# A change to a kernel

A Trainium2 kernel in raw Bass. Each change is traced through the code before it is run; then its result is given, and at the end why.

## The inputs

From the reference program:

~~~python
D_MODEL = 1024
BATCH = 1
SEQ = 256
DEPTH = 2
N_A = DEPTH // 2
N_B = DEPTH - N_A
D_FF = 2816
LRU_WIDTH = D_MODEL
LRU_BLOCKS = 4
LRU_BW = LRU_WIDTH // LRU_BLOCKS
CONV_W = 4
LRU_C = 8.0
N_HEADS = 16
HEAD_DIM = 64
D_ATTN = N_HEADS * HEAD_DIM
Q_BLOCK = 128
EPS = 1e-6
GRID_W = 64
CTX_LEN = 256
FOUR_GROUPS = 4
FOUR_GC = D_MODEL // 8
FOUR_WIDTH = FOUR_GROUPS * FOUR_GC
NA_HEADS = 8
NA_HEAD_DIM = D_MODEL // 16
NA_WIDTH = NA_HEADS * NA_HEAD_DIM
NA_WIN_ROWS = 8
NA_WIN_COLS = 16
POOL_SIZES = (2, 4, 8, 16)
POOL_GC = D_MODEL // len(POOL_SIZES)
MLP_HIDDEN = 4 * D_MODEL
N_MOD = 6
RMS_EPS = 1e-6
N_EVEN = (DEPTH + 1) // 2
N_ODD = DEPTH // 2
_drawn_inputs = setup_inputs
def setup_inputs(seed=0):
    out = dict(first_inputs(seed))
    for name, value in second_inputs(seed + 1).items():
        if name != "x":
            out[name + "_2"] = value
    return out
def setup_inputs(seed=0):
    import zlib
    import numpy as np
    out = dict(_drawn_inputs(seed))
    spreads = {}
    factors = {'ffn1_norm': 8.0,
     'mix_norm': 4.568,
     'a_b_r': 8.0,
     'a_b_i': 8.0,
     'kv_norm': 5.112,
     'k_norm': 8.0,
     'q_norm': 8.0,
     'ffn2_norm': 8.0,
     'norm1_g_2': 7.466,
     'norm2_g_2': 14.7,
     'q_norm_g_2': 24.853,
     'k_norm_g_2': 8.0,
     'rpb_2': 64.0,
     'pool_scale_2': 28.168}
    for name, (base, spread) in spreads.items():
        noise = np.random.default_rng([zlib.crc32(name.encode()), seed]).standard_normal(out[name].shape)
        drawn = base * np.exp(spread * noise) if base else spread * noise
        out[name] = __import__('jax').numpy.asarray(drawn.astype(out[name].dtype))
    for name, factor in factors.items():
        out[name] = (out[name] * factor).astype(out[name].dtype)
    return out
~~~

## The kernel

This version passes the check below. Parts that the changes do not touch are left out, as marked.

~~~python
from contextlib import ExitStack
import numpy as np
from concourse import bass, mybir
F32 = mybir.dt.float32
F32R = mybir.dt.float32r
ALU = mybir.AluOpType
ACT = mybir.ActivationFunctionType
AX_X = mybir.AxisListType.X
P = 128
D = 1024
T = 256
NC = D // P
# ... lines 13 to 16 left out
CONV = 4
HD = 64
EPS = 1e-6
# ... lines 20 to 23 left out
AHEAD = 6
FFU = 4 * FFS + 2
MODG = 6
PHASES = [("ffn0", FFU), ("rec", 8), ("gate", 8), ("r", 2), ("i", 2), ("wout", 8), ("ffn1", FFU),
          ("k", 8), ("v", 8), ("ffn2", FFU), ("q", 8), ("wo", 8), ("ffn3", FFU),
          ("fq2", 8), ("k2", 4), ("v2", 4), ("four", 2), ("woe", 8), ("mlp0", 4 * MLS),
          ("pool", 2), ("mlp1", 4 * MLS)]
AT = {}
_n = 0
for _name, _count in PHASES:
    AT[_name] = _n
# ... lines 35 to 37 left out
SMALL = ["ffn1_0", "ffn1_1", "mix_0", "mix_1", "kv", "ffn2_0", "ffn2_1", "n1_0", "n1_1", "n2_0", "n2_1",
# ... lines 39 to 52 left out
OPS = {n: i for i, n in enumerate("ffn0 mix0 y ffn1 kv ffn2 mix1 att ffn3 even mixed mlp0 pooled mlp1".split())}
ACC = {n: i for i, n in enumerate("ffn0 rec gate r i wout ffn1 k v ffn2 q wo ffn3 fq2 k2 v2 woe mlp0 pool mlp1".split())}
RD = {n: i for i, n in enumerate("ffn0 rec gate wout ffn1 k v ffn2 q wo ffn3 fq2 k2 v2 woe mlp0 pool mlp1".split())}
NORMS = "start ffn0 wout ffn1 ctx ffn2 wo ffn3 woe mlp0 pool".split()
NRM = {n: i for i, n in enumerate(NORMS)}
# ... lines 58 to 60 left out
STEPS = {"ffn0": 0, "ffn1": FFS, "ffn2": 2 * FFS, "ffn3": 3 * FFS, "mlp0": 4 * FFS, "mlp1": 4 * FFS + MLS}
class Signals:
    def __init__(self, sem):
# ... lines 64 to 82 left out
        self.ms_ready = sem("ms_ready")
        self.root_ready = sem("root_ready")
# ... lines 85 to 156 left out
def build(nc, stream, x_in, ctx_in, small, consts, late, cnt, tab, out):
    with ExitStack() as es:
# ... lines 159 to 176 left out
        buf5 = sb("buf5", NC * (T + CONV - 1))
        psum = es.enter_context(nc.psum_tensor("psum", [P, 8, 512], F32))
# ... lines 179 to 188 left out
        pad = buf5[:, :].rearrange("p (k t) -> p k t", k=NC)
        t2, sil, h32 = buf5[:, 0:512], buf5[:, 512:768], buf5[:, 768:1280]
        mod_rows = buf5[0:4, 1280:1792]
        ms, root_t = nrm[:, 0:512], nrm[:, 512:1024]
        head_rs = buf5[:, 1536:2048]
# ... lines 194 to 213 left out
        S = Signals(sem)
# ... lines 215 to 235 left out
        def _(pool):
            gp = nc.gpsimd
            def sum_squares(n):
                for b in range(1, 4):
# ... lines 240 to 243 left out
                    gp.tensor_tensor(a, a, buf[4][:, half(b)], ALU.add).then_inc(S.pool_sum, 1)
                pool.wait_ge(S.pool_sum, 3 * n + 3)
                gp.tensor_tensor(buf[4][:, 0:T], buf[4][:, 0:T], buf[4][:, T:2 * T], ALU.add).then_inc(S.ssq_ready, 1)
            pool.wait_ge(S.hi_ready, 4)
            pool.dma_start(cst[:, CC["tri"]:], consts[:, CC["tri"]:]).then_inc(S.mixer_consts_in, 16)
            for n, name in enumerate(NORMS):
                if name == "ctx":
                    pool.dma_start(buf[3][:, :], ctx_in).then_inc(S.ctx_in, 16)
                if name == "woe":
                    pool.wait_ge(S.acc_ready, 4 * ACC["ffn3"] + 4)
                    pool.dma_start(buf5[:, 0:NLATE], late).then_inc(S.late_in, 16)
# ... lines 255 to 262 left out
        def _(act):
            sc = nc.scalar
            nxt = [0]
            def split_hi(c, i=0):
# ... lines 267 to 271 left out
                sc.activation(w_hi[:, u], raw[:, u], ACT.Copy).then_inc(S.hi_ready, 1)
            def pump_to(last):
                while nxt[0] <= min(last, UNITS - 1):
                    split_hi(nxt[0])
                    nxt[0] += 1
# ... lines 277 to 282 left out
            def square(n, src, b):
                if b == 0 and n:
                    act.wait_ge(S.ms_psum, n)
                sc.activation(buf[4][:, half(b)], src[:, half(b)], ACT.Square).then_inc(S.sq_ready, 1)
            def root(n):
                act.wait_ge(S.ms_ready, n + 1)
                sc.activation(root_t[:, 0:T], ms[:, 0:T], ACT.Sqrt).then_inc(S.root_ready, 1)
            def gain_operand(gain, name, norm=True, early=0):
                for b in range(4):
                    x_updated(name, b)
                    for k in (2 * b, 2 * b + 1):
                        sc.activation(u_hi[:, k, 0:T], x[:, k, :], ACT.Identity, scale=col(gain, k))\
                          .then_inc(S.operand_hi, 1)
                    if norm:
                        square(NRM[name], x_t, b)
                pump_to(early - 1)
                if norm:
                    root(NRM[name])
            def norm_only(name):
                for b in range(4):
                    x_updated(name, b)
                    square(NRM[name], x_t, b)
                root(NRM[name])
            def buffer_operand(src, ready, base=0):
                for b in range(4):
                    act.wait_ge(ready, base + b + 1)
                    sc.activation(u_hi[:, 2 * b:2 * b + 2, 0:T], ck(src)[:, 2 * b:2 * b + 2, :], ACT.Copy)\
                      .then_inc(S.operand_hi, 2)
            def swiglu(name):
                c0, h0, g0 = AT[name], STEPS[name], MODG * int(name[3])
                def copy_rows(g):
                    act.wait_ge(S.mod_rows, g + 1)
                    if not isinstance(g, int) or g:
                        act.wait_ge(S.mod_turned, g)
                    sc.activation(mod_rows, psum[0:4, 6, :], ACT.Copy).then_inc(S.mod_copied, 1)
                def hidden(j, par, c, i=0, n_units=4, rows=None):
                    act.wait_ge(S.up_scaled, h0 + j + 1)
                    sc.activation(sil, t2[:, 0:T], ACT.Silu).then_inc(S.gated, 1)
                    for n in range(min(n_units, 2)):
                        split_hi(c + n, i)
                    act.wait_ge(S.hid_f32, h0 + j + 1)
                    sc.activation(hid_hi[:, par, 0:T], h32[:, 0:T], ACT.Copy).then_inc(S.hid_hi_ready, 1)
                    if rows is not None:
                        copy_rows(rows)
                    for n in range(2, n_units):
                        split_hi(c + n, i)
                pump_to(c0 + AHEAD + 4)
                with act.Fori(0, (FFS - 2) // 4) as i:
                    for s in range(4):
                        hidden(4 * i + s, s % 2, c0 + 5 + 4 * s + AHEAD, 2 * i, rows=g0 + i if s == 1 else None)
                hidden(FFS - 2, 0, c0 + FFU - 5 + AHEAD)
                hidden(FFS - 1, 1, None, n_units=0, rows=g0 + MODG - 1)
                split_hi(c0 + FFU - 1 + AHEAD)
                nxt[0] = c0 + FFU + AHEAD
            def sqrelu(name):
                c0, h0 = AT[name], STEPS[name]
                assert nxt[0] == c0 + AHEAD
                def hidden(j, par):
                    act.wait_ge(S.hid_f32, h0 + j + 1)
                    sc.activation(hid_hi[:, par, :], h32, ACT.Copy).then_inc(S.hid_hi_ready, 1)
                pump_to(c0 + 1 + AHEAD)
                with act.Fori(0, (MLS - 2) // 2) as i:
                    for s in range(2):
                        c = c0 + 2 + 4 * s + AHEAD
# ... lines 347 to 351 left out
                nxt[0] = c0 + 4 * MLS - 6 + AHEAD
                pump_to(c0 + 4 * MLS - 5 + AHEAD)
                hidden(MLS - 2, 0)
                pump_to(c0 + 4 * MLS - 3 + AHEAD)
                hidden(MLS - 1, 1)
                pump_to(c0 + 4 * MLS - 1 + AHEAD)
            def head_norm(name, t, pieces, w):
                for b in range(pieces):
                    act.wait_ge(S.acc_read, 4 * RD["fq2" if name == "q2" else name] + b + 1 + (2 if name == "q2" else 0))
                    sc.activation(buf[4][:, half(b)], t[:, half(b)], ACT.Square).then_inc(S.head_sq, 1)
            def head_root(name, w):
                act.wait_ge(S.head_ms, HN[name] + 1)
                sc.activation(root_t[0:16, 0:w], ms[0:16, 0:w], ACT.Sqrt).then_inc(S.head_root, 1)
            act.wait_ge(S.params_in, 16)
            sc.activation(ty("cond", n=16), col("cond", n=16), ACT.Silu).then_inc(S.cond_silu, 1)
            act.wait_ge(S.cond_silu, 1)
            sc.activation(cond[:, :, 0:2], ty("cond", n=16).rearrange("p (k c) -> p k c", c=2), ACT.Copy).then_inc(S.cond_hi_ready, 1)
            act.wait_ge(S.lam_abs, 1)
            sc.activation(ty("e", n=NC), ty("negabs", n=NC), ACT.Exp).then_inc(S.lam_exp, 1)
            pump_to(1)
            for b in range(4):
                x_updated("start", b)
                for k in (2 * b, 2 * b + 1):
                    sc.activation(u_hi[:, k, 0:T], x[:, k, :], ACT.Identity, scale=col("ffn1_0", k))\
# ... lines 376 to 379 left out
            pump_to(AHEAD + 1)
            root(0)
            swiglu("ffn0")
            gain_operand("mix_0", "ffn0")
            pump_to(AT["rec"] + 7 + 3)
            xc = ck(buf[0])
            for b in range(4):
                act.wait_ge(S.acc_read, 4 * RD["rec"] + b + 1)
                for k in (2 * b, 2 * b + 1):
                    sc.activation(xc[:, k, :], pad[:, k, 0:T], ACT.Identity, bias=col("cb", k), scale=col("cw0", k))\
                      .then_inc(S.conv_first, 1)
            pump_to(AT["gate"] + 7)
            for b in range(4):
                act.wait_ge(S.conv_tap, NC * (CONV - 2) + 2 * b + 2)
                sc.activation(u_hi[:, 2 * b:2 * b + 2, T:2 * T], xc[:, 2 * b:2 * b + 2, :], ACT.Copy)\
                  .then_inc(S.xc_hi, 1)
            pump_to(AT["i"] + 1)
            for b in range(4):
                act.wait_ge(S.acc_read, 4 * RD["gate"] + b + 1)
                sc.activation(buf[1][:, half(b)], buf[1][:, half(b)], ACT.Gelu_apprx_tanh).then_inc(S.gelu_done, 1)
            r, ig, tn = ck(buf[2]), ck(buf[3]), ck(buf[4])
            for g, (dst, bias, name) in enumerate(((r, "br", "r"), (ig, "bi", "i"))):
                for k in range(NC):
                    act.wait_ge(S.acc_ready, 4 * ACC[name] + k // 2 + 1)
                    sc.activation(dst[:, k, :], bank2(4 * g + k // 2)[:, k % 2, :], ACT.Sigmoid, bias=col(bias, k))\
                      .then_inc(S.gates_read, 1)
            pump_to(AT["wout"] + 3)
            act.wait_ge(S.lam_ready, 2)
            act.wait_ge(S.ms_psum, NRM["ffn0"] + 1)
            act.wait_ge(S.gates_read, NC)
            for k in range(NC):
                sc.activation(tn[:, k, :], r[:, k, :], ACT.Tanh, scale=ty("sp8", k)).then_inc(S.lru_tanh, 1)
            act.wait_ge(S.lru_tanh, NC)
            for k in range(NC):
                sc.activation(r[:, k, :], r[:, k, :], ACT.Exp, scale=ty("nsp8", k)).then_inc(S.lru_decay, 1)
            for b in range(4):
                act.wait_ge(S.lru_m2, b + 1)
# ... lines 417 to 423 stand in the diff
            act.wait_ge(S.ms_psum, NRM["ffn1"] + 1)
            head_norm("k", buf[1], 4, T)
            head_root("k", T)
            pump_to(AT["ffn2"] + AHEAD - 1)
            act.wait_ge(S.acc_ready, 4 * ACC["v"] + 4)
            gain_operand("ffn1_1", "ffn1", norm=False)
            act.wait_ge(S.ctx_in, 16)
# ... lines 431 to 443 stand in the diff
            head_root("q", T)
            pump_to(AT["wo"] + 4)
            zs = [buf[3], buf[4]]
            sp_t = buf5
            n_att = 4 * STICK
            def decay_terms(g):
                act.wait_ge(S.z_masked, g + 1)
                if g:
                    act.wait_ge(S.cum_ready, g)
                sc.activation(sp_t[:, 0:n_att], zs[g % 2][:, 0:n_att], ACT.Abs).then_inc(S.z_abs, 1)
                act.wait_ge(S.z_abs, g + 1)
                sc.activation(sp_t[:, 0:n_att], sp_t[:, 0:n_att], ACT.Exp, scale=-1.0).then_inc(S.e_ready, 1)
                act.wait_ge(S.e_ready, g + 1)
                sc.activation(sp_t[:, 0:n_att], sp_t[:, 0:n_att], ACT.Ln, bias=1.0).then_inc(S.l_ready, 1)
            sc.preload_act_table_set("natural_log_exp_and_others")
            decay_terms(0)
            for g in range(4):
                if g < 3:
                    decay_terms(g + 1)
                act.wait_ge(S.w_arg, g + 1)
                sc.activation(zs[g % 2][:, 0:n_att], zs[g % 2][:, 0:n_att], ACT.Exp).then_inc(S.w_ready, 1)
# ... lines 465 to 471 stand in the diff
            buffer_operand(buf[3], S.full_ready, 0)
            pump_to(AT["k2"] + 2)
            act.wait_ge(S.ms_psum, NRM["ffn3"] + 1)
            head_norm("q2", buf[0][:, 1024:2048], 2, T)
            pump_to(AT["v2"] + 3)
            head_root("q2", T)
            act.wait_ge(S.head_sum, HN["q2"] + 1)
            head_norm("k2", buf[1], 4, 512)
            head_root("k2", 512)
            pump_to(AT["four"] + 1)
            for g in range(4):
                act.wait_ge(S.dft1, g + 1)
                if g >= 2:
                    act.wait_ge(S.dft2, g - 1)
                elif g == 0:
                    act.wait_ge(S.head_sum, HN["k2"] + 1)
                sc.activation(buf[4][:, 1024 + (g % 2) * 512:1536 + (g % 2) * 512], psum[:, 4 + g % 2, :], ACT.Copy)\
# ... lines 489 to 492 left out
                sc.activation(hid_hi[:, g % 2, 0:T], psum[:, 6, 0:T], ACT.Copy).then_inc(S.mixed_hi, 1)
                act.wait_ge(S.dft3, g + 1)
                sc.activation(u_hi[:, g, 0:T], psum[:, 7, 0:T], ACT.Copy).then_inc(S.operand_hi, 1)
            pump_to(AT["woe"] + 4)
            pt = [buf[0][:, 0:1024], buf5[:, 1024:2048]]
            def na_exp(n):
                act.wait_ge(S.na_max, n + 1)
                e = buf5[:, (n % 2) * 512:(n % 2) * 512 + 512]
                sc.activation(e, e, ACT.Exp, bias=ty("na", 4 * (n % 2) + 1), accum_out=ty("na", 4 * (n % 2) + 2))\
                  .then_inc(S.na_e, 1)
            def na_turn(n):
# ... lines 504 to 508 left out
                sc.activation(dst, psum[:, 2 + qt, :].rearrange("p (k q) -> p k q", k=4), ACT.Copy)\
                  .then_inc(S.na_tout, 1)
            def na_hi(m):
                act.wait_ge(S.na_o, 2 * m + 2)
                sc.activation(u_hi[:, 4 + m, 0:T], psum[:, 4 + m % 2, 0:T], ACT.Copy).then_inc(S.operand_hi, 1)
# ... lines 514 to 521 left out
            pump_to(AT["mlp0"] + AHEAD - 1)
# ... lines 523 to 526 left out
            for g in range(4):
                act.wait_ge(S.pooled, g + 1)
                sc.activation(u_hi[:, 2 * g:2 * g + 2, 0:T],
                              buf[g][:, 1088:1600].rearrange("p (k t) -> p k t", k=2), ACT.Copy)\
                  .then_inc(S.operand_hi, 2)
            pump_to(AT["mlp1"] + AHEAD - 1)
# ... lines 533 to 539 left out
        def _(dve):
# ... lines 541 to 543 left out
            def link(ins):
                chain[0] += 1
                ins.then_inc(S.dve_chain, 1)
                dve.wait_ge(S.dve_chain, chain[0])
# ... lines 548 to 551 left out
            def pump_to(last):
                while nxt[0] <= min(last, UNITS - 1):
                    split_lo(nxt[0])
                    nxt[0] += 1
            def acc_ready(name, b):
                dve.wait_ge(S.acc_ready, 4 * ACC[name] + b + 1)
            def inverse_root(m, r, y):
                link(ve.reciprocal(y, r))
                link(ve.scalar_tensor_tensor(r, y, -0.5, m, ALU.mult, ALU.mult))
                link(ve.tensor_tensor(r, r, y, ALU.mult))
                return ve.scalar_tensor_tensor(y, r, 1.5, y, ALU.add, ALU.mult)
            def rms(name):
                n = NRM[name]
                dve.wait_ge(S.ms_psum, n + 1)
                ve.tensor_scalar(ms[:, 0:T], psum[:, 7, 0:T], 1.0 / D, EPS, ALU.mult, ALU.add).then_inc(S.ms_ready, 1)
                dve.wait_ge(S.root_ready, n + 1)
                link(inverse_root(ms[:, 0:T], root_t[:, 0:T], rstd[:, :]))
            def update_x(name, coef=None):
                for b in range(4):
                    acc_ready(name, b)
                    if coef is None or isinstance(coef, float):
                        ins = ve.scalar_tensor_tensor(x_t[:, half(b)], psum[:, b, :], coef or 1.0, x_t[:, half(b)],
                                                      ALU.mult, ALU.add)
                    else:
                        for k in (2 * b, 2 * b + 1):
                            ins = ve.scalar_tensor_tensor(x[:, k, :], bank2(b)[:, k % 2, :], coef(k), x[:, k, :],
                                                          ALU.mult, ALU.add)
# ... lines 579 to 584 left out
            def update_and_operand(name, op, gain, coef):
                for b in range(5):
                    if b < 4:
                        acc_ready(name, b)
                        ve.scalar_tensor_tensor(x_t[:, half(b)], psum[:, b, :], coef, x_t[:, half(b)],
                                                ALU.mult, ALU.add).then_inc(S.acc_read, 1)
                    if b:
                        for k in (2 * b - 2, 2 * b - 1):
                            dve.wait_ge(S.operand_hi, NC * OPS[op] + k + 1)
                            ve.scalar_tensor_tensor(u_lo[:, k, 0:T], x[:, k, :], col(gain, k), u_hif[:, k, 0:T],
                                                    ALU.mult, ALU.subtract).then_inc(S.operand_ready, 1)
# ... lines 596 to 600 left out
            def full_norm(src, dst, gain, shift, done):
                for b in range(4):
                    link(ve.tensor_tensor(ck(dst)[:, 2 * b:2 * b + 2, :], src[:, 2 * b:2 * b + 2, :],
                                          over2(rstd[:, :]), ALU.mult))
                    for k in (2 * b, 2 * b + 1):
                        ins = ve.tensor_scalar(ck(dst)[:, k, :], ck(dst)[:, k, :], gain(k), shift(k),
                                               ALU.mult, ALU.add)
                    ins.then_inc(done, 1)
            def swiglu(name):
                c0, h0, g0 = AT[name], STEPS[name], MODG * int(name[3])
                l, j0 = int(name[3]) // 2, 4 * MODG * (int(name[3]) % 2)
                def hidden(j, par, c, i=0, n_units=4):
                    dve.wait_ge(S.up_ready, h0 + j + 1)
                    ve.tensor_tensor(t2.rearrange("p (k t) -> p k t", k=2), bank2(4 + par), over2(rstd[:, :]),
                                     ALU.mult).then_inc(S.up_scaled, 1)
                    if n_units:
                        split_lo(c, i)
                    dve.wait_ge(S.gated, h0 + j + 1)
                    ve.tensor_tensor(h32[:, 0:T], sil, t2[:, T:2 * T], ALU.mult).then_inc(S.hid_f32, 1)
                    if n_units > 1:
                        split_lo(c + 1, i)
                    dve.wait_ge(S.hid_hi_ready, h0 + j + 1)
                    ve.tensor_tensor(hid_lo[:, par, 0:T], h32[:, 0:T], hid_hif[:, par, 0:T], ALU.subtract)\
                      .then_inc(S.hid_ready, 1)
                    for n in range(2, n_units):
                        split_lo(c + n, i)
                pump_to(c0 + AHEAD + 4)
                with dve.Fori(0, (FFS - 2) // 4) as i:
                    for s in range(4):
                        hidden(4 * i + s, s % 2, c0 + 5 + 4 * s + AHEAD, 2 * i)
                        if s == 2:
                            modulation(l, j0 + 4 * i, g0 + i)
                hidden(FFS - 2, 0, c0 + FFU - 5 + AHEAD)
                hidden(FFS - 1, 1, None, n_units=0)
                split_lo(c0 + FFU - 1 + AHEAD)
                nxt[0] = c0 + FFU + AHEAD
            def last_modulation(f):
                modulation(f // 2, 4 * MODG * (f % 2) + 4 * MODG - 4, MODG * (f + 1) - 1)
            def modulation(l, j, g):
                dve.wait_ge(S.mod_turned, g + 1)
                where = bass.ds(j, 4) if not isinstance(j, int) else slice(j, j + 4)
                ve.tensor_reduce(mod[:, l, where, :], psum[:, 7, 0:16].rearrange("p (m t c) -> p m c t", m=4, t=2),
                                 AX_X, ALU.add).then_inc(S.mod_read, 1)
            def modulation_bias(l):
                dve.wait_ge(S.mod_read, 2 * MODG * (l + 1))
                bias = prm[:, COL["bmod"] + 48 * l:COL["bmod"] + 48 * (l + 1)].unsqueeze(2).broadcast_to([P, 48, 2])
                link(ve.tensor_tensor(mod[:, l, :, :], mod[:, l, :, :], bias, ALU.add))
# ... lines 648 to 651 left out
            def scale_gain(dst, l, n, gain, c=0):
                link(ve.scalar_tensor_tensor(ty(dst, n=NC), part(l, n, c=c), 1.0, col(gain, n=NC), ALU.add, ALU.mult))
            def sqrelu(name):
                c0, h0 = AT[name], STEPS[name]
                assert nxt[0] == c0 + AHEAD
                def hidden(j, par, c, i=0, last_step=False):
                    dve.wait_ge(S.up_ready, h0 + j + 1)
                    ve.tensor_scalar(t2, psum[:, 4 + par, :], 0.0, None, ALU.max).then_inc(S.up_scaled, 1)
                    dve.wait_ge(S.up_scaled, h0 + j + 1)
# ... lines 661 to 664 left out
                    dve.wait_ge(S.hid_hi_ready, h0 + j + 1)
                    ve.tensor_tensor(hid_lo[:, par, :], h32, hid_hif[:, par, :], ALU.subtract).then_inc(S.hid_ready, 1)
                    for n in range(0 if last_step else 2, 4):
                        split(c + n, i)
                last = min(c0 + 4 * MLS + AHEAD, UNITS)
# ... lines 670 to 672 left out
                pump_to(c0 + 1 + AHEAD)
                with dve.Fori(0, (MLS - 2) // 2) as i:
                    for s in range(2):
                        hidden(2 * i + s, s, c0 + 2 + 4 * s + AHEAD, i)
                hidden(MLS - 2, 0, c0 + 4 * MLS - 6 + AHEAD)
                hidden(MLS - 1, 1, c0 + 4 * MLS - 2 + AHEAD, last_step=True)
                nxt[0] = last
            def head_norm(name, t, chunks, w, gain, b0):
                n = HN[name]
                dve.wait_ge(S.head_sum, n + 1)
                ve.tensor_scalar(ms[0:16, 0:w], psum[0:16, HEAD_BANK[name], 0:w], 1.0 / HD, EPS, ALU.mult, ALU.add)\
                  .then_inc(S.head_ms, 1)
                dve.wait_ge(S.head_root, n + 1)
                inverse_root(ms[0:16, 0:w], root_t[0:16, 0:w], head_rs[0:16, 0:w]).then_inc(S.head_rs, 1)
# ... lines 687 to 694 left out
            link(ve.tensor_scalar(ty("relu", n=NC), col("lam", n=NC), -1.0, 0.0, ALU.mult, ALU.max))
            link(ve.tensor_scalar(ty("q", n=NC), col("lam", n=NC), 0.0, None, ALU.max))
            link(ve.tensor_tensor(ty("negabs", n=NC), ty("relu", n=NC), ty("q", n=NC), ALU.add))
# ... lines 698 to 702 left out
            pump_to(AHEAD + 1)
            rms("start")
            swiglu("ffn0")
            update_and_operand("ffn0", "mix0", "mix_0", 0.5)
            last_modulation(0)
            link(ve.memset(pad[:, :, 0:CONV - 1], 0.0))
            rms("ffn0")
# ... lines 710 to 712 left out
            link(ve.tensor_scalar(den, e, 2.0, None, ALU.add))
            link(ve.reciprocal(den, den))
            link(ve.tensor_tensor(q, e, den, ALU.mult))
            link(ve.tensor_tensor(q2, q, q, ALU.mult))
            link(ve.tensor_scalar(poly, q2, 1.0 / 15, None, ALU.mult))
            for m in (13, 11, 9, 7, 5, 3):
                link(ve.scalar_tensor_tensor(poly, poly, 1.0 / m, q2, ALU.add, ALU.mult))
            link(ve.scalar_tensor_tensor(poly, poly, 1.0, q, ALU.add, ALU.mult))
            link(ve.scalar_tensor_tensor(poly, poly, 2.0, ty("relu", n=NC), ALU.mult, ALU.add))
# ... lines 722 to 729 left out
            for tap in range(1, CONV):
                for k in range(NC):
# ... lines 732 to 735 left out
                    ve.scalar_tensor_tensor(xc[:, k, :], pad[:, k, tap:tap + T], col(f"cw{tap}", k), xc[:, k, :],
                                            ALU.mult, ALU.add).then_inc(S.conv_tap, 1)
# ... lines 738 to 748 left out
            pump_to(AT["wout"] + 3)
# ... lines 750 to 752 left out
                  .then_inc(S.mixed_in, 1)
            for b in range(4):
                dve.wait_ge(S.lru_decay, 2 * b + 2)
                dve.wait_ge(S.mixed_in, b + 1)
                link(ve.tensor_tensor(buf[0][:, half(b)], buf[2][:, half(b)], buf[2][:, half(b)], ALU.mult))
                ve.scalar_tensor_tensor(buf[4][:, half(b)], buf[0][:, half(b)], 1.0, buf[4][:, half(b)],
                                        ALU.add, ALU.mult).then_inc(S.lru_m2, 1)
            a, hs = ck(buf[2]), ck(buf[0])
            for b in range(4):
                dve.wait_ge(S.lru_sqrt, b + 1)
                link(ve.tensor_tensor(buf[3][:, half(b)], buf[3][:, half(b)], buf[4][:, half(b)], ALU.mult))
                for k in (2 * b, 2 * b + 1):
                    ins = ve.tensor_tensor_scan(hs[:, k, :], a[:, k, :], ck(buf[3])[:, k, :], 0.0, ALU.mult, ALU.add)
                link(ins)
                dve.wait_ge(S.gelu_done, b + 1)
                ve.tensor_tensor(buf[1][:, half(b)], buf[0][:, half(b)], buf[1][:, half(b)], ALU.mult)\
                  .then_inc(S.lru_y, 1)
# ... lines 770 to 776 stand in the diff
            last_modulation(1)
            modulation_bias(0)
            rms("ffn1")
            for dst, n, gain, c in (("G1", 1, "n1_0", 0), ("Gc", 1, "n1_0", 1), ("G2", 4, "n2_0", 0)):
                scale_gain(dst, 0, n, gain, c)
            pump_to(AT["v"] + 4)
            for b in range(4):
                acc_ready("k", b)
                ve.tensor_tensor(ck(buf[1])[:, 2 * b:2 * b + 2, :], bank2(b), over2(rstd[:, :]), ALU.mult)\
                  .then_inc(S.acc_read, 1)
            head_norm("k", buf[1], NC, T, "kg", 0)
            pump_to(AT["ffn2"] + AHEAD - 1)
            for b in range(4):
                acc_ready("v", b)
                ve.tensor_tensor(ck(buf[0])[:, 2 * b:2 * b + 2, :], bank2(4 + b), over2(rstd[:, :]), ALU.mult)\
                  .then_inc(S.acc_read, 1)
            gain_operand_lo("ffn2", "ffn1_1")
# ... lines 794 to 804 stand in the diff
                for k in (2 * b, 2 * b + 1):
                    ins = ve.tensor_scalar(ck(buf[3])[:, k, :], ck(buf[3])[:, k, :], ty("Gc", k), part(0, 0, k, 1),
                                           ALU.mult, ALU.add)
                ins.then_inc(S.ctx_full, 1)
            for b in range(4):
# ... lines 810 to 819 stand in the diff
                ve.tensor_tensor(ck(buf[0])[:, 2 * b:2 * b + 2, :], bank2(b), over2(rstd[:, :]), ALU.mult)\
                  .then_inc(S.acc_read, 1)
            head_norm("q", buf[0], NC, T, "qg", 4)
            pump_to(AT["wo"] + 4)
            n_att = 4 * STICK
            zs, sp_t = [buf[3], buf[4]], buf5
            def heads4(t):
                return t[:, 0:n_att].rearrange("p (h c) -> p h c", h=4)
            def mask_scores(g):
                dve.wait_ge(S.z_ready, g + 1)
                if g >= 2:
                    dve.wait_ge(S.o_ready, g - 1)
                if g == 0:
                    dve.wait_ge(S.mixer_consts_in, 16)
                ve.scalar_tensor_tensor(heads4(zs[g % 2]), psum[:, 0:4, 0:STICK], HD ** -0.5,
                                        stick.unsqueeze(1).broadcast_to([P, 4, STICK]), ALU.mult, ALU.add)\
                  .then_inc(S.z_masked, 1)
            def softplus(g):
                dve.wait_ge(S.l_ready, g + 1)
                ve.scalar_tensor_tensor(sp_t[:, 0:n_att], zs[g % 2][:, 0:n_att], 0.0, sp_t[:, 0:n_att],
                                        ALU.max, ALU.add).then_inc(S.sp_ready, 1)
            mask_scores(0)
            softplus(0)
            for g in range(4):
                if g < 3:
                    mask_scores(g + 1)
                dve.wait_ge(S.cum_ready, g + 1)
                ve.tensor_tensor(heads4(zs[g % 2]), heads4(zs[g % 2]), psum[:, 4:8, 0:STICK], ALU.subtract)\
                  .then_inc(S.w_arg, 1)
                if g < 3:
                    softplus(g + 1)
                dve.wait_ge(S.operand_hi, NC * OPS["att"] + 2 * g + 2)
                ve.tensor_tensor(u_lo[:, 2 * g:2 * g + 2, 0:T], bank2(4), u_hif[:, 2 * g:2 * g + 2, 0:T],
# ... lines 853 to 859 stand in the diff
            last_modulation(3)
            modulation_bias(1)
            rms("ffn3")
            full_norm(x, buf[3], lambda k: ty("G1", k), lambda k: part(0, 0, k), S.full_ready)
            buffer_operand_lo("even", buf[3])
            for dst, n, gain in (("H1", 1, "n1_1"), ("H2", 4, "n2_1")):
                scale_gain(dst, 1, n, gain)
            link(ve.tensor_tensor(ty("Gp", n=NC), part(1, 2), col("pscale", n=NC), ALU.mult))
            pump_to(AT["fq2"] + 7 + 3)
            for b in range(4):
                acc_ready("fq2", b)
                ve.tensor_copy(buf[0][:, half(b)], psum[:, b, :]).then_inc(S.acc_read, 1)
            pump_to(AT["k2"] + 3 + 2)
            for b in range(4):
                acc_ready("k2", b)
                ve.tensor_copy(buf[1][:, half(b)], psum[:, 4 + b, :]).then_inc(S.acc_read, 1)
# ... lines 876 to 900 left out
            for n in range(2):
                dve.wait_ge(tab_in[n], 16)
                w = tabs[n][:, 0:TABW].rearrange("p (e c) -> p e c", c=HD)
                ve.tensor_tensor(w, w, colmask.unsqueeze(1).broadcast_to([P, TABW // HD, HD]), ALU.add)\
                  .then_inc(S.tab_ready, 1)
            def na_scores(n):
                h, qt = n // 2, n % 2
                s = buf5[:, (n % 2) * 512:(n % 2) * 512 + 512]
# ... lines 909 to 914 left out
                ve.scalar_tensor_tensor(s[:, 0:T], psum[:, n % 2, 0:T], HD ** -0.5, tabs[h // 4][:, at:at + T],
                                        ALU.mult, ALU.add)
# ... lines 917 to 920 left out
                link(ve.tensor_reduce(ty("na", a), s, AX_X, ALU.max))
                ve.tensor_scalar(ty("na", a + 1), ty("na", a), -1.0, None, ALU.mult).then_inc(S.na_max, 1)
            def na_normalise(n):
                s = buf5[:, (n % 2) * 512:(n % 2) * 512 + 512]
                a = 4 * (n % 2)
                dve.wait_ge(S.na_e, n + 1)
                link(ve.reciprocal(ty("na", a + 3), ty("na", a + 2)))
# ... lines 928 to 940 left out
            pump_to(AT["mlp0"] + AHEAD - 1)
            update_x("woe", lambda k: part(0, 2, k))
            rms("woe")
# ... lines 944 to 947 left out
            rms("mlp0")
# ... lines 949 to 951 left out
            for g in range(4):
# ... lines 953 to 955 left out
                link(ve.tensor_tensor(u[:, :, 8:8 + T], x[:, 2 * g:2 * g + 2, :], over2(rstd[:, :]), ALU.mult))
                for k in range(2):
                    ins = ve.tensor_scalar(u[:, k, 8:8 + T], u[:, k, 8:8 + T], ty("H1", 2 * g + k),
                                           part(1, 0, 2 * g + k), ALU.mult, ALU.add)
                link(ins)
            dve.wait_ge(S.cnt_in, 16)
            for g in range(4):
# ... lines 963 to 965 left out
                for level in range(g + 1):
                    step = 1 << level
                    size -= step
                    link(ve.tensor_tensor(dst[:, :, 0:size], src[:, :, 0:size], src[:, :, step:step + size], ALU.add))
                    src, dst, other = dst, other, dst
                at = 8 - (1 << g)
                link(ve.tensor_tensor(src[:, :, at:at + T], src[:, :, at:at + T], over2(inv_cnt[:, g, :]), ALU.mult))
                pooled = buf[g][:, 1088:1600].rearrange("p (k t) -> p k t", k=2)
                if g % 2:
                    link(ve.tensor_copy(a[:, :, at:at + T], src[:, :, at:at + T]))
# ... lines 976 to 982 left out
            pump_to(AT["mlp1"] + AHEAD - 1)
            update_x("pool", lambda k: ty("Gp", k))
            rms("pool")
# ... lines 986 to 990 left out
        def _(pe):
# ... lines 992 to 998 left out
            def norm_sum(name):
                n = NRM[name]
                pe.wait_ge(S.ssq_ready, n + 1)
                if n == 0:
                    pe.wait_ge(S.consts_in, 16)
                if name[:3] == "ffn":
                    pe.wait_ge(S.mod_read, MODG * (int(name[3]) + 1))
                te.matmul(psum[:, 7, 0:T], ones, buf[4][:, 0:T], start=True, stop=True).then_inc(S.ms_psum, 1)
# ... lines 1007 to 1051 left out
                if q == 0 and not (isinstance(g, int) and g == 0):
                    pe.wait_ge(S.mod_copied, g)
                if q == 0 and not isinstance(g, int):
                    pe.wait_ge(S.mod_read, g - 1)
                for kk in range(2):
                    at = slice((c % RING) * UNIT + kk * 512, (c % RING) * UNIT + (kk + 1) * 512)
                    k = 2 * q + kk
                    ins = te.matmul(psum[0:4, 6, :], cond[:, k, :], w_hi[:, at], start=k == 0, stop=False,
                                    skip_group_check=True)
                    if kk == 0:
                        ins.then_inc(S.unit_used, 1)
                    ins = te.matmul(psum[0:4, 6, :], cond[:, k, :], w_lo[:, at], start=False, stop=k == NC - 1,
                                    skip_group_check=True)
                if q == 3:
                    ins.then_inc(S.mod_rows, 1)
            def turn_modulation():
# ... lines 1068 to 1077 stand in the diff
                def down(j, par, c, i=0, first=False, last=False):
                    pe.wait_ge(S.hid_ready, h0 + j + 1)
                    one_k(c, i, hid_hi[:, par, 0:T], hid_lo[:, par, 0:T], 0, first, last)
                if g0 == 0:
# ... lines 1082 to 1089 stand in the diff
                with pe.Fori(0, (FFS - 2) // 4) as i:
                    for s in range(4):
                        j, c = 2 + 4 * i + s, c0 + 9 + 4 * s
                        up(c, 2 * i, j, s % 2, h0)
                        modulate(c + 2, 2 * i, s, g0 + i + 1)
                        if s == 0:
                            turn_modulation()
                        down(j - 1, 1 - s % 2, c + 3, 2 * i)
                down(FFS - 1, 1, c0 + FFU - 1, last=True)
                pe.wait_ge(S.mod_copied, g0 + MODG)
                pe.wait_ge(S.mod_read, g0 + MODG - 1)
                turn_modulation()
            def sqrelu(name):
                c0, h0 = AT[name], STEPS[name]
                def down(j, par, c, i=0, first=False, last=False):
                    pe.wait_ge(S.hid_ready, h0 + j + 1)
                    for n in range(2):
                        one_k(c + n, i, hid_hi[:, par, n * T:(n + 1) * T], hid_lo[:, par, n * T:(n + 1) * T], 0,
                              first and n == 0, last and n == 1)
                up(c0, 0, 0, 0, h0, name)
                up(c0 + 2, 0, 1, 1, h0)
                down(0, 0, c0 + 4, first=True)
                with pe.Fori(0, (MLS - 2) // 2) as i:
                    for s in range(2):
                        j, c = 2 + 2 * i + s, c0 + 6 + 4 * s
                        up(c, i, j, s, h0)
# ... lines 1116 to 1138 left out
            swiglu("ffn0", "start")
            project("rec", "mix0", 0, lambda b: read("ffn0", b), hooks={1: lambda: norm_sum("ffn0")})
            pe.wait_ge(S.ms_ready, NRM["ffn0"] + 1)
# ... lines 1142 to 1153 left out
            project("wout", "y", 0)
            swiglu("ffn1", "wout")
# ... lines 1156 to 1159 left out
            project("k", "kv", 0, lambda b: read("ffn1", b), hooks={0: lambda: norm_sum("ffn1")})
            pe.wait_ge(S.ms_ready, NRM["ffn1"] + 1)
# ... lines 1162 to 1171 left out
            swiglu("ffn2", "ctx")
            project("q", "mix1", 0, lambda b: read("ffn2", b), hooks={1: lambda: norm_sum("ffn2")})
            qt_, kt_ = ck(buf[0]), ck(buf[1])
            pe.wait_ge(S.ms_ready, NRM["ffn2"] + 1)
            head_sums("q", buf[4], NC, T, lambda: None)
            head_spread("q", NC, T, 4)
            zs, sp_t = [buf[3], buf[4]], buf5
# ... lines 1179 to 1203 left out
            def attend(g):
                pe.wait_ge(S.w_ready, g + 1)
                for h in range(4):
# ... lines 1207 to 1211 left out
                    ins = te.matmul(dst[:, P:T], buf[2][:, D + f:D + f + HD], w[:, T:STICK], start=False, stop=True,
# ... lines 1213 to 1221 left out
            project("wo", "att", 0)
            swiglu("ffn3", "wo")
            norm_sum("ffn3")
            project("fq2", "even", 0, lambda b: read("ffn3", b))
# ... lines 1226 to 1256 left out
            dftc = buf5[:, 1024:1024 + 2 * P]
            def token_dft(g):
# ... lines 1259 to 1265 left out
                for qt in range(2):
                    at = qt * 512
                    ins = te.matmul(psum[:, 4 + g % 2, :], buf[4][:, at + g * P:at + (g + 1) * P],
                                    buf5[:, at:at + 512], start=qt == 0, stop=qt == 1)
# ... lines 1270 to 1290 left out
            pt = [buf[0][:, 0:1024], buf5[:, 1024:2048]]
# ... lines 1292 to 1300 left out
            def na_turn(n):
                qt = n % 2
                p = buf5[:, (n % 2) * 512:(n % 2) * 512 + 512]
# ... lines 1304 to 1328 left out
            norm_sum("woe")
            sqrelu("mlp0")
            norm_sum("mlp0")
            block_diagonal("pool", 0, 0, lambda n: operand("pooled", 2 * n + 1))
            norm_sum("pool")
            sqrelu("mlp1")
def weight_stream(w):
    units = np.zeros((UNITS, P, UNIT), np.float32)
    def k_in(m):
        return m.reshape(-1, P, D)
    def n_out(m):
        return m.reshape(NC, P, -1, P).transpose(2, 1, 0, 3).reshape(-1, P, D)
# ... lines 1341 to 1346 left out
        l, c0 = f // 2, AT[f"ffn{f}"]
# ... lines 1348 to 1359 left out
        c0 = AT[name]
# ... lines 1361 to 1368 left out
    whole = {"gate": a_in[:, :D], "rec": a_in[:, D:], "wout": w["a_w_out"][0], "k": w_kv[:, :D], "v": w_kv[:, D:],
             "q": w["b_w_q"][0], "wo": w["b_w_o"][0], "fq2": w_even[:, :D], "woe": w["w_out_even_2"][0]}
# ... lines 1371 to 1374 left out
    units[AT["k2"]:AT["k2"] + 4] = halves(w_even[:, D:D + 512])
    units[AT["v2"]:AT["v2"] + 4] = halves(w_even[:, D + 512:])
# ... lines 1377 to 1437 left out
def kernel(**inputs):
# ... lines 1439 to 1454 left out
    return got.reshape(P, NC, T).transpose(2, 1, 0).reshape(1, T, D)
~~~

## The check

Each version is built for the chip and then run in the instruction-level simulator with its race detector on. The run must end, and the outputs must be finite and agree with the reference within bounds. A version can fail by a data race, a semaphore race, a deadlock, NaN or inf, wrong values, a read of memory that it has not written, or a refusal by the build. The simulator fills memory that was never written with NaN and refuses most reads of bytes that still belong to an earlier tile. The race detector takes semaphore waits and drains, with what follows from them, as order. Queue order serves between TensorE's matmuls and transposes, except in the row-tile case below; on another engine it does not order a compute instruction's write after an earlier compute instruction's read, whatever the distance. It also counts as data races, when nothing orders them, two engines on one PSUM bank and 32-partition quadrant, reads included; two matmuls from different row tiles of one tiling mode into one bank and quadrant; and two Pool instructions in which different Q7 cores both read or both write the same 16 partitions, the cores being counted from each operand's start partition. A wait on an engine's compute instruction covers its earlier compute instructions. Most reads of SBUF or PSUM bytes last written under another tensor's name are refused, padding included.

## Change 1, to the kernel above

~~~diff
--- before.py
+++ after.py
@@ -417,7 +417,7 @@
                 sc.activation(buf[4][:, half(b)], buf[4][:, half(b)], ACT.Sqrt).then_inc(S.lru_sqrt, 1)
             buffer_operand(buf[1], S.lru_y)
             pump_to(AT["ffn1"] + AHEAD - 1)
-            gain_operand("ffn2_0", "wout", early=AT["ffn1"] + AHEAD + 4)
+            gain_operand("ffn2_0", "wout", early=AT["ffn1"] + AHEAD + 5)
             swiglu("ffn1")
             gain_operand("kv", "ffn1")
             pump_to(AT["v"] + 4)
@@ -431,13 +431,16 @@
             act.wait_ge(S.head_sum, HN["k"] + 1)
             for b in range(4):
                 square(NRM["ctx"], buf[3], b)
-            root(NRM["ctx"])
+            pump_to(AT["ffn2"] + AHEAD + 4)
+            act.wait_ge(S.ms_ready, NRM["ctx"] + 1)
+            sc.activation(root_t[:, T:2 * T], ms[:, T:2 * T], ACT.Sqrt).then_inc(S.root_ready, 1)
+            swiglu("ffn2")
+            gain_operand("mix_1", "ffn2")
+            pump_to(AT["q"] + 7)
             for b in range(4):
                 act.wait_ge(S.ctx_full, b + 1)
                 sc.activation(u_hi[:, 2 * b:2 * b + 2, T:2 * T], ck(buf[3])[:, 2 * b:2 * b + 2, :], ACT.Copy)\
                   .then_inc(S.ctx_hi, 1)
-            swiglu("ffn2")
-            gain_operand("mix_1", "ffn2")
             pump_to(AT["q"] + 7 + 3)
             act.wait_ge(S.ms_psum, NRM["ffn2"] + 1)
             head_norm("q", buf[0], 4, T)
@@ -465,7 +468,7 @@
                 act.wait_ge(S.o_ready, g + 1)
                 sc.activation(u_hi[:, 2 * g:2 * g + 2, 0:T], bank2(4), ACT.Copy).then_inc(S.operand_hi, 2)
             pump_to(AT["ffn3"] + AHEAD - 1)
-            gain_operand("ffn2_1", "wo", early=AT["ffn3"] + AHEAD + 4)
+            gain_operand("ffn2_1", "wo", early=AT["ffn3"] + AHEAD + 5)
             swiglu("ffn3")
             norm_only("ffn3")
             pump_to(AT["fq2"] + 3)
@@ -770,7 +773,7 @@
             buffer_operand_lo("y", buf[1])
             pump_to(AT["ffn1"] + AHEAD - 1)
             update_and_operand("wout", "ffn1", "ffn2_0", 1.0)
-            pump_to(AT["ffn1"] + AHEAD + 3)
+            pump_to(AT["ffn1"] + AHEAD + 4)
             rms("wout")
             swiglu("ffn1")
             update_and_operand("ffn1", "kv", "kv", 0.5)
@@ -794,11 +797,17 @@
             for b in range(4):
                 dve.wait_ge(S.v_turned, b + 1)
                 ve.tensor_copy(buf[2][:, half(b)], psum[:, b, :]).then_inc(S.v_out, 1)
+            pump_to(AT["ffn2"] + AHEAD + 4)
             dve.wait_ge(S.ms_psum, NRM["ctx"] + 1)
-            ve.tensor_scalar(ms[:, 0:T], psum[:, 7, 0:T], 1.0 / D, EPS, ALU.mult, ALU.add).then_inc(S.ms_ready, 1)
+            ve.tensor_scalar(ms[:, T:2 * T], psum[:, 7, 0:T], 1.0 / D, EPS, ALU.mult, ALU.add).then_inc(S.ms_ready, 1)
+            swiglu("ffn2")
+            update_and_operand("ffn2", "mix1", "mix_1", 0.5)
+            last_modulation(2)
+            rms("ffn2")
+            pump_to(AT["q"] + 7)
             dve.wait_ge(S.root_ready, NRM["ctx"] + 1)
-            rc = ms[:, T:2 * T]
-            link(inverse_root(ms[:, 0:T], root_t[:, 0:T], rc))
+            rc = buf5[:, 1792:2048]
+            link(inverse_root(ms[:, T:2 * T], root_t[:, T:2 * T], rc))
             for b in range(4):
                 link(ve.tensor_tensor(ck(buf[3])[:, 2 * b:2 * b + 2, :], ck(buf[3])[:, 2 * b:2 * b + 2, :],
                                       over2(rc), ALU.mult))
@@ -810,10 +819,6 @@
                 dve.wait_ge(S.ctx_hi, b + 1)
                 ve.tensor_tensor(u_lo[:, 2 * b:2 * b + 2, T:2 * T], ck(buf[3])[:, 2 * b:2 * b + 2, :],
                                  u_hif[:, 2 * b:2 * b + 2, T:2 * T], ALU.subtract).then_inc(S.ctx_lo, 1)
-            swiglu("ffn2")
-            update_and_operand("ffn2", "mix1", "mix_1", 0.5)
-            last_modulation(2)
-            rms("ffn2")
             pump_to(AT["q"] + 7 + 3)
             for b in range(4):
                 acc_ready("q", b)
@@ -853,7 +858,7 @@
                                  ALU.subtract).then_inc(S.operand_ready, 2)
             pump_to(AT["ffn3"] + AHEAD - 1)
             update_and_operand("wo", "ffn3", "ffn2_1", 1.0)
-            pump_to(AT["ffn3"] + AHEAD + 3)
+            pump_to(AT["ffn3"] + AHEAD + 4)
             rms("wo")
             swiglu("ffn3")
             update_x("ffn3", 0.5)
@@ -1068,10 +1073,11 @@
                 for m in range(4):
                     ins = te.transpose(psum[:, 7, 4 * m:4 * m + 4], mod_rows[:, m * P:(m + 1) * P], ident[0:4, 0:4])
                 ins.then_inc(S.mod_turned, 1)
-            def up(c, i, j, par, h0, op=None):
+            def up(c, i, j, par, h0, op=None, between=lambda: None):
                 if not isinstance(j, int) or j >= 2:
                     pe.wait_ge(S.up_scaled, h0 + j - 1)
                 all_k(c, i, bank2(4 + par)[:, 0, :], op)
+                between()
                 all_k(c + 1, i, bank2(4 + par)[:, 1, :]).then_inc(S.up_ready, 1)
             def swiglu(name, norm):
                 c0, h0, g0 = AT[name], STEPS[name], MODG * int(name[3])
@@ -1082,8 +1088,7 @@
                     pe.wait_ge(S.cond_ready, 1)
                 for q in range(4):
                     modulate(c0 + q, 0, q, g0)
-                up(c0 + 4, 0, 0, 0, h0, name)
-                norm_sum(norm)
+                up(c0 + 4, 0, 0, 0, h0, name, between=lambda: norm_sum(norm))
                 up(c0 + 6, 0, 1, 1, h0)
                 pe.wait_ge(S.ms_ready, NRM[norm] + 1)
                 down(0, 0, c0 + 8, first=True)
~~~

### Trace

1. Hunks in order.
 - ACT: `early` for ffn2_0 goes from AHEAD + 4 to AHEAD + 5, so its last unit moves from c0+9 to c0+10.
 - ACT: the ctx root moves to `root_t[:, T:2*T]` and `ms[:, T:2*T]`, after a pump to ffn2+10. The `ctx_hi` copies move behind `swiglu("ffn2")`, `gain_operand("mix_1", ...)` and a pump to q+7.
 - ACT: the same +1 for ffn3.
 - DVE: the pump before `rms("wout")` goes to +4.
 - DVE: pump to ffn2+10, ctx mean into `ms[:, T:2*T]`; swiglu, mix1 update, last_modulation(2), rms("ffn2") and a pump to q+7 now precede the ctx inverse root. `rc` becomes `buf5[:, 1792:2048]`.
 - DVE: the old swiglu block is removed; the pump before `rms("wo")` gains one.
 - PE: `up` gains `between`; `norm_sum(norm)` (bank 7) runs between units c0+4 and c0+5.

2. PE order inside `up(c0 + 4, 0, 0, 0, h0, name, between=...)`. The first all_k accumulates in bank 4 columns 0:256, then the ones matmul goes to `psum[:, 7, 0:T]`, then bank 4 columns 256:512. Can the inserted matmul break bank 4's accumulation? Its start flag clears only bank 7 bits, and the group for the first half has ended. TensorE writes land in issue order (the Trainium skill's page on PSUM). The groups are not disturbed.

3. Is bank 7 still read by another engine when norm_sum is issued one unit earlier?
 - ffn1: the earlier readers are ACT's Sigmoid reads of gate i. `y` operands depend on them, and wout precedes.
 - ffn2: DVE's v reads of `bank2(4 + b)` precede `gain_operand_lo("ffn2", ...)`. The first all_k has `op=name` and so takes the operand counts before norm_sum. Only the second all_k lacks them, and it follows in both versions.
 - ffn3: the `w_arg` subtraction over banks 4:8 precedes the att operand.
 - Afterwards `pe.wait_ge(S.ms_ready, NRM[norm] + 1)` precedes down(0) and every turn_modulation, so the read of the sum is covered.

4. Ring arithmetic. RING and the split waits are left out. The printed pattern is that, with units through c0-1 issued, both engines pump to c0+5; so unit u needs at most u-6 begun. The new pump to c0+10 therefore needs at most c0+4 begun. Could c0+4 be waiting for something after the pump? It needs modulate q=0..3 and the operands. `update_and_operand` finishes on DVE before its pump, and ACT's u_hi writes finish before `pump_to(early - 1)`. For ffn1 modulate needs `mod_copied` 6, reached when ffn0's last `copy_rows` ended. norm_sum comes after c0+4, so c0+4 does not wait for `ms_ready`. In the loop, the next splits start at c0+5+AHEAD = c0+11, matching nxt after c0+10. ACT and DVE both stop at c0+10, so lo never lacks its hi.

5. ffn2 start.
 - ACT: pump to c0+5, operand hi, four ctx squares, pump to c0+10, wait `ms_ready` 5 (NRM ctx is 4), root.
 - DVE: lo operands, v copies, pump to c0+10, wait `ms_psum` 5, mean, inc `ms_ready` to 5, then swiglu.
 - PE: modulate with mod_copied 12, c0+4, norm_sum needing ssq_ready 5 from squares already issued by ACT, c0+5, c0+6, c0+7, wait ms_ready 5.
 No engine waits on a later instruction of a partner. Swiglu on DVE does not need the ctx root, since it scales by `rstd` from rms("ffn1"), which nothing has rewritten.

6. Semaphore counts for roots. ACT increments root_ready to 5 for ctx, then to 6 in `gain_operand("mix_1", "ffn2")`. DVE now waits 6 in rms("ffn2") first, then 5 for ctx. Both values come from one engine in order, and 6 covers 5. ms_ready is 5 then 6 from DVE. No count can be met by another increment.

7. Lifetimes of the parked values. `ms[:, T:2*T]` is nrm 256:512 and `root_t[:, T:2*T]` is nrm 768:1024. During ffn2 and rms("ffn2") only columns 0:T of each are written. The next wide users are the `k2` head norm with w=512, much later and through waits. DVE's later read of the mean is ordered through ms_ready, ACT, root_ready. The head-norm k reads of `root_t[0:16, 0:T]` used to be followed by the ctx root at the same columns; now root("ffn2") is the next writer, and its wait for ms_ready 6 covers those earlier DVE instructions. The `ms[:, 0:T]` rewrite in rms("ffn2") follows the linked read in inverse_root, and ACT's read is covered by the head_root wait.

8. New `rc`. buf5 has 8·259 = 2072 columns, so 1792:2048 fits. t2, sil and h32 end at 1280, mod_rows at 1792. head_rs starts at 1536, but the q norm uses w=256, columns 1536:1792, ending exactly where rc starts. Could PE still read rc's columns from head_spread k? That has w=T as well. The pad users date from before wout. inverse_root first writes y by reciprocal, before any read of rc, and is linked throughout. In attention, Abs may write up to 4·STICK columns; it waits `z_masked`, issued by DVE after linked head-norm instructions that cover all rc reads.

9. buf[3] now holds raw ctx across ffn2. The printed swiglu touches buf5, hid, u, mod and buf[4], and not buf[3]. The mix_1 squares write buf[4] after ms_psum 5. ACT's squares of buf[3] precede ctx root, so DVE's in-place scaling is after them. The next writer is mask_scores(0): ACT's reads are covered by `ctx_hi`, and DVE's own ctx_lo reads by the links inside head_norm("q"). ctx_full, ctx_hi and ctx_lo retain their counts of 4.

10. Does anything read u_hi or u_lo columns T:2T between the old and new place? The printed ffn2 and q operands use 0:T, and the 512-wide copies of k2 show that both halves are used there. The PE wait for ctx_lo is on left-out lines. Modulation values used, `part(0, 0, k, 1)` and Gc, belong to layer 0; ffn2's modulation writes layer 1.

11. q phase. After swiglu nxt is q+6. Pump to q+7 needs at most q+1 begun; mix1 operands are complete before it, and the hook norm_sum("ffn2") needs mod_read 18, given by last_modulation(2) ahead of rms. Then DVE sets ctx_full b=1..4, ACT answers ctx_hi 1..4, DVE makes ctx_lo; neither has a pending pump in that exchange. PE already has q+7, so project q can end. Both engines then pump to q+10.

12. Weighing: no cycle, overlap or count mismatch was found on printed lines. The riskiest new access is rc in buf5 held beside head_rs and mod_rows; the w=T head norm and the 1792 boundary close it. The residual risk is a left-out PE wait on ctx_lo before ffn2, or a hidden user of buf[3]. The forecast is that it passes.

Verdict before the run: it passes the check (chance of passing: 84 in 100).

### Result

The version passed the check.

## Why change 1 passed

A near version deadlocked:

~~~text
DeadlockException: Deadlock detected!
simulate(): machine quiescent with 13 timeline(s) still parked — deadlock:
  Core 0: DVE waits for ACT, ACT waits for DVE.
  The program has branches, so an instruction said to be still to come may never run.
  Core 0: DVE is stuck at I-2408 (TensorTensor, kernel.py:554): hi_ready (Sem108) is 128 and must be >= 129. ACT I-677 (Activation, kernel.py:272) would add 1, but comes 2 instructions after I-674, where ACT is stuck; 159 more instructions would add to it.
[cut]
~~~

From that version to this one:

~~~diff
--- before.py
+++ after.py
@@ -418,5 +418,5 @@
             buffer_operand(buf[1], S.lru_y)
             pump_to(AT["ffn1"] + AHEAD - 1)
-            gain_operand("ffn2_0", "wout", early=AT["ffn1"] + AHEAD + 4)
+            gain_operand("ffn2_0", "wout", early=AT["ffn1"] + AHEAD + 5)
             swiglu("ffn1")
             gain_operand("kv", "ffn1")
@@ -469,5 +469,5 @@
                 sc.activation(u_hi[:, 2 * g:2 * g + 2, 0:T], bank2(4), ACT.Copy).then_inc(S.operand_hi, 2)
             pump_to(AT["ffn3"] + AHEAD - 1)
-            gain_operand("ffn2_1", "wo", early=AT["ffn3"] + AHEAD + 4)
+            gain_operand("ffn2_1", "wo", early=AT["ffn3"] + AHEAD + 5)
             swiglu("ffn3")
             norm_only("ffn3")
~~~

The pass rests on ACT and DVE pumping the same units before they exchange the mean. For ffn1, `gain_operand` runs `pump_to(early - 1)` and then `root`. With `early` at `AHEAD + 5`, ACT splits through c0+10, which matches DVE's `pump_to(AT["ffn1"] + AHEAD + 4)` before `rms("wout")`.

The near version kept `AHEAD + 4` on ACT, so ACT stopped at c0+9 while DVE went to c0+10. FFS is not printed. Taking 2816/128 = 22 gives FFU = 90 and c0 = 90+8+8+2+2+8 = 118, so c0+10 is unit 128. The message has `hi_ready` at 128 (units 0 to 127) and DVE needing 129. The 129th increment was still to come, behind I-674. That is likely the Sqrt of `root`, waiting for `ms_ready`, which DVE increments only after its pump.

The printed difference is just the two `early` values. The ffn3 pair has the same mismatch, but the run stopped before reaching it.

Unit c0+10 can be split before the exchange because PE issues the matmuls of the units up to c0+4 ahead of `norm_sum(norm)`, as it already did before the change, so that slot's release does not depend on the norm. RING is left out, so the bound of six is inferred. The deciding rule comes from the code and the message: a wait must not precede, on its own engine, the increment its partner needs first.

On a chip. No chip run of this version is shown, and a pass in the simulator leaves that open.

The trace in hindsight. The forecast was right. Step 4 decided it: the new pump reaches c0+10 on both engines and "lo never lacks its hi", which is exactly what the near version broke. The counts hold on recount: `early` + 5 gives c0+10, `ms_ready` 5 for ctx, `mod_read` 18, buf5 8·259 = 2072. Step 4's six-unit bound was inferred with RING left out, and step 10 left the PE wait on `ctx_lo` to unseen lines. The pass settles in the simulator the doubts over that wait and over a hidden user of `buf[3]`.

To carry over. When a weight-split pump placed before a norm handshake is lengthened on one engine, work out the last unit on both engines, including the `early - 1` offset. Then check that the producer issues that unit before it waits for the consumer's later increment.
